# A change to a kernel

A Trainium2 kernel in raw Bass. Each change is traced through the code before it is run; then its result is given, and at the end why.

## The inputs

From the reference program:

~~~python
D_MODEL = 1024
BATCH = 1
SEQ = 512
DEPTH = 2
GRID_W = 64
CTX_LEN = 256
HEAD_DIM = 64
A_HEADS = D_MODEL // 128
A_KV_HEADS = A_HEADS // 4
A_GROUP = A_HEADS // A_KV_HEADS
B_HEADS = D_MODEL // 256
B_VDIM = 2 * HEAD_DIM
A_WIDTH = A_HEADS * HEAD_DIM
B_WIDTH = B_HEADS * B_VDIM
D_MIX = A_WIDTH + B_WIDTH
A_Q = A_HEADS * HEAD_DIM
A_KV = A_KV_HEADS * HEAD_DIM
B_QK = B_HEADS * 2 * HEAD_DIM
B_V = B_HEADS * B_VDIM
COL_SIZES = (A_Q, A_KV, A_KV, B_QK, B_QK, B_V)
D_IN = sum(COL_SIZES)
D_FF = ((8 * D_MODEL // 3 + 127) // 128) * 128
CONV_W = 3
Q_BLOCK = 128
ROPE_THETA = 10000.0
EPS = 1e-6
kernel_name = "hybrid_gqa_diffattn_convffn_dit"
_drawn_inputs = setup_inputs
def setup_inputs(seed: int = 0) -> dict:
    key = jax.random.key(seed)
    ks = jax.random.split(key, 24)
    f32 = jnp.float32
    nrm = lambda k, shape, s: jax.random.normal(k, shape, f32) * s
    return {
        "x": nrm(ks[0], (BATCH, SEQ, D_MODEL), 1.0),
        "c": nrm(ks[1], (BATCH, D_MODEL), 1.0),
        "ctx": nrm(ks[2], (BATCH, CTX_LEN, D_MODEL), 1.0),
        "c_ctx": nrm(ks[3], (D_MODEL,), 1.0),
        "w_ada": nrm(ks[4], (DEPTH, D_MODEL, 6 * D_MODEL), 0.3 * D_MODEL ** -0.5),
        "b_ada": nrm(ks[5], (DEPTH, 6 * D_MODEL), 0.02),
        "g_attn": 1.0 + nrm(ks[6], (DEPTH, D_MODEL), 0.02),
        "w_in": nrm(ks[7], (DEPTH, D_MODEL, D_IN), D_MODEL ** -0.5),
        "g_qa": 1.0 + nrm(ks[8], (DEPTH, HEAD_DIM), 0.02),
        "g_ka": 1.0 + nrm(ks[9], (DEPTH, HEAD_DIM), 0.02),
        "lam_q1": nrm(ks[10], (DEPTH, HEAD_DIM), 0.1),
        "lam_k1": nrm(ks[11], (DEPTH, HEAD_DIM), 0.1),
        "lam_q2": nrm(ks[12], (DEPTH, HEAD_DIM), 0.1),
        "lam_k2": nrm(ks[13], (DEPTH, HEAD_DIM), 0.1),
        "g_sub": 1.0 + nrm(ks[14], (DEPTH, B_VDIM), 0.02),
        "w_o": nrm(ks[15], (DEPTH, D_MIX, D_MODEL), D_MIX ** -0.5),
        "g_ffn": 1.0 + nrm(ks[16], (DEPTH, D_MODEL), 0.02),
        "w_up": nrm(ks[17], (DEPTH, D_MODEL, 2 * D_FF), D_MODEL ** -0.5),
        "conv_w": nrm(ks[18], (DEPTH, CONV_W, 2 * D_FF), CONV_W ** -0.5),
        "conv_b": nrm(ks[19], (DEPTH, 2 * D_FF), 0.02),
        "w_down": nrm(ks[20], (DEPTH, D_FF, D_MODEL), D_FF ** -0.5),
        "g_final": 1.0 + nrm(ks[21], (D_MODEL,), 0.02),
    }
def setup_inputs(seed=0):
    import zlib
    import numpy as np
    out = dict(_drawn_inputs(seed))
    spreads = {}
    factors = {'g_attn': 8.0,
     'g_qa': 8.0,
     'g_ka': 8.0,
     'lam_q1': 8.0,
     'lam_k1': 8.0,
     'lam_q2': 4.483,
     'lam_k2': 3.747,
     'g_sub': 8.0,
     'g_ffn': 8.0,
     'conv_b': 8.0,
     'g_final': 2.742}
    for name, (base, spread) in spreads.items():
        noise = np.random.default_rng([zlib.crc32(name.encode()), seed]).standard_normal(out[name].shape)
        drawn = base * np.exp(spread * noise) if base else spread * noise
        out[name] = __import__('jax').numpy.asarray(drawn.astype(out[name].dtype))
    for name, factor in factors.items():
        out[name] = (out[name] * factor).astype(out[name].dtype)
    return out
~~~

## The kernel

This version passes the check below. Parts that the changes do not touch are left out, as marked.

~~~python
import math
from contextlib import ExitStack
import concourse.bass as bass
from concourse import mybir
D = 1024
DEPTH = 2
SEQ, CTX = 512, 256
TOK = SEQ + CTX
GRID_W = 64
P = 128
HD = 64
KT = D // P
A_HEADS, A_KV, B_HEADS = D // 128, D // 512, D // 256
FF_TILES = ((8 * D // 3 + 127) // 128)
EPS = 1e-6
SCALE = HD ** -0.5
N_ADA = 6 * KT
UNIT = 1024
PARTS = [8, 8, FF_TILES - 16]
IN_TILES = 3 * A_HEADS // 4 + 3 * B_HEADS
FIRST_TILES = 2
B_TILE = 6
HEAD_ROWS = 2 * (B_TILE - 1)
LAYER_UNITS = IN_TILES + KT + 2 * FF_TILES + len(PARTS) * KT
N_UNITS = DEPTH * LAYER_UNITS
RAW, RING = 2, 4
PROBS = 8
TURNS = 2
K_STEP = {0: 2, 1: 4}
FIRST_ADA = 2 * KT
# ... lines 31 to 37 stand in the diff
S_GATTN = S_BADA + DEPTH * N_ADA
S_GFFN = S_GATTN + DEPTH * KT
S_GFIN = S_GFFN + DEPTH * KT
S_CONV = S_GFIN + KT
S_GSUB = S_CONV + DEPTH * 2 * FF_TILES * 4
S_GQ = S_GSUB + DEPTH
S_GK = S_GQ + DEPTH
S_SEL = S_GK + DEPTH
S_C = S_SEL + 5 * HEAD_ROWS
S_END = S_C + 2 * KT
LAM_COLS = DEPTH * 4 * HD
def token_groups(l):
    return [(0, SEQ), (SEQ, TOK)] if l < DEPTH - 1 else [(0, SEQ)]
def unit0(l):
    return l * LAYER_UNITS
def in_unit(l, u):
    return unit0(l) + u
def wo_unit(l):
    return unit0(l) + IN_TILES
def up_unit(l, part):
    return wo_unit(l) + KT + sum(2 * n + KT for n in PARTS[:part])
def down_unit(l, part):
    return up_unit(l, part) + 2 * PARTS[part]
def bank_of(c):
    return 2 * ((c % LAYER_UNITS - IN_TILES) % 4)
def unit_runs(a, b):
    runs = []
    while a < b:
        n = (b - a) // RING
        runs.append((a, RING, n) if n else (a, b - a, 1))
        a += runs[-1][1] * runs[-1][2]
    return runs
def evac_index(n):
    l, r = divmod(n, LAYER_UNITS)
    return l * (LAYER_UNITS - IN_TILES) + r - IN_TILES
def unit_kind(u):
    if u < B_TILE:
        return "kv"[u] if u < FIRST_TILES else "q"
    return "kvq"[(u - B_TILE) % 3]
def unit_groups(l, u):
    return token_groups(l) if unit_kind(u) == "q" else [(0, SEQ), (SEQ, TOK)]
def unit_banks(u):
    return {0: (0, 1), 1: (2, 3), 2: (4, 5), 3: (6, 7), 4: (0, 1), 5: (2, 3), 6: (0, 1)}.get(u, (7, 7))
def mixing_plan(l, counts):
    ops = []
# ... lines 83 to 89 left out
    for g, j, half in a_order:
        t0 = groups[g][0] + half * 256
        items.append(dict(kind="A", g=g, j=j, t0=t0, t1=t0 + 256, lanes=4))
# ... lines 93 to 116 left out
    for y in units:
# ... lines 118 to 120 left out
        else:
            w = windows[(u - B_TILE) // 3]
            at = spread(*w, 4)[(u - B_TILE) % 3:][:1] * 3
            step = (w[1] - w[0]) / 3
            at = [w[0] + step * ((u - B_TILE) % 3 + f) for f in (0, .5, 1)]
# ... lines 126 to 162 left out
    def rope(y):
        u = y["u"]
        before = rope_free.get(u < 12)
        y["temps"] = None
        if u >= 12 and not before:
            y["temps"] = [it for it in items if it["kind"] == "A"][-1]["S"][-1]
# ... lines 169 to 257 left out
    def home(y):
# ... lines 259 to 261 left out
        elif b == 1:
            last = [it for it in items if it["kind"] == "A" and it["j"] == 2][-1]
# ... lines 264 to 268 left out
    def attention(it):
# ... lines 270 to 339 left out
        for j, kt in enumerate(it["kt"]):
# ... lines 341 to 355 left out
            if j == 0:
                need += [prev_item["done"]] if prev_item else plan["FM"]
# ... lines 358 to 368 left out
        it["done"] = it["OC"]
        if not B:
            it["OA"] = op("DVE", "OA", .68, n + .9, [it["OC"]], it=it)
            it["done"] = it["OA"]
# ... lines 373 to 426 left out
def backbone(nc, x_in, cc_in, small_in, lam_in, tab_in, sel_in, first_in, ada_in, w_in, out, x_spill):
# ... lines 428 to 434 left out
    KB = 1024
    R_X = base
    R_H = R_X + 32 * KB
    R_QKV = R_H + 48 * KB
    R_O = R_QKV + 54 * KB
# ... lines 440 to 443 left out
    def place(name, shape, dt, offset):
        return nc.alloc_sbuf_tensor_at(name, shape, dt, offset=offset)
# ... lines 446 to 452 left out
    x_sb = place("x_sb", [P, KT, TOK], f32, R_X)
    p_sb = place("p_sb", [P, PROBS, TOK], f32, R_X)
    pt_hi = [place(f"pt_hi{i}", [P, SEQ], f32r, R_X + (24 + 4 * i) * KB) for i in range(TURNS)]
    pt_lo = [place(f"pt_lo{i}", [P, SEQ], f32r, R_X + (26 + 4 * i) * KB) for i in range(TURNS)]
    ka_hi = place("ka_hi", [P, TOK], f32r, R_QKV)
    ka_lo = place("ka_lo", [P, TOK], f32r, R_QKV + 3 * KB)
    va = place("va", [P, TOK // P, 2, 2, HD], f32r, R_QKV + 6 * KB)
    qa_hi = [place(f"qa_hi{j}", [P, TOK], f32r, R_QKV + (12 + 6 * j) * KB) for j in range(4)]
    qa_lo = [place(f"qa_lo{j}", [P, TOK], f32r, R_QKV + (15 + 6 * j) * KB) for j in range(4)]
    a_raw = [place(f"a_raw{u}", [P, TOK], f32, R_QKV + (36 + 3 * u) * KB) for u in range(B_TILE)]
    a_sq = [place(f"a_sq{i}", [P, TOK], f32, R_X + (12 + 3 * i) * KB) for i in range(2)]
    sel_rows = place("sel_rows", [HEAD_ROWS, 5, P], f32, R_X + 18 * KB)
    head_r = place("head_r", [HEAD_ROWS, TOK], f32, R_X + 20 * KB + 512)
    b_home = [36, 12, 36, 12]
    kb_hi = [place(f"kb_hi{b}", [P, TOK], f32r, R_QKV + (b_home[b] + 0) * KB) for b in range(B_HEADS)]
    kb_lo = [place(f"kb_lo{b}", [P, TOK], f32r, R_QKV + (b_home[b] + 3) * KB) for b in range(B_HEADS)]
    qb_hi = [place(f"qb_hi{b}", [P, TOK], f32r, R_QKV + (b_home[b] + 6) * KB) for b in range(B_HEADS)]
    qb_lo = [place(f"qb_lo{b}", [P, TOK], f32r, R_QKV + (b_home[b] + 9) * KB) for b in range(B_HEADS)]
    vb_hi = [place(f"vb_hi{b}", [P, TOK // P, P], f32r, R_QKV + (b_home[b] + 12) * KB) for b in range(B_HEADS)]
    vb_lo = [place(f"vb_lo{b}", [P, TOK // P, P], f32r, R_QKV + (b_home[b] + 15) * KB) for b in range(B_HEADS)]
    ptmp = [place(f"ptmp{i}", [P, TOK], f32, R_QKV + (30 + 3 * i) * KB) for i in range(2)]
    b_raw = [place(f"b_raw{i}", [P, TOK], f32, R_O + (18 + 3 * i) * KB) for i in range(2)]
    rope_at = [R_O + 12 * KB, R_QKV]
    straight = [place(f"straight{i}", [P, SEQ], f32, rope_at[i]) for i in range(2)]
    swapped = [place(f"swapped{i}", [P, SEQ], f32, rope_at[i] + 2 * KB) for i in range(2)]
    c_bc = place("c_bc", [P, 2, D], f32, R_X + 24 * KB)
    sqsum = place("sqsum", [P, TOK], f32, R_QKV + 48 * KB)
    h_hi = place("h_hi", [P, KT, TOK], f32r, R_H)
    h_lo = place("h_lo", [P, KT, TOK], f32r, R_H + 24 * KB)
    y_sb = place("y_sb", [P, KT, SEQ], f32, R_H)
    osq = place("osq", [P, 2, TOK], f32, R_QKV + 48 * KB)
    oh = place("oh", [P, KT, TOK], f32r, R_QKV)
    ol = place("ol", [P, KT, TOK], f32r, R_QKV + 24 * KB)
    a_hi = place("a_hi", [P, 8, TOK], f32r, R_QKV)
    a_lo = place("a_lo", [P, 8, TOK], f32r, R_QKV + 24 * KB)
    o_sb = place("o_sb", [P, KT, TOK], f32, R_O)
    conv_g = place("conv_g", [P, TOK], f32, R_O)
    conv_v = place("conv_v", [P, TOK], f32, R_O + 3 * KB)
    sqt = place("sqt", [P, 2, TOK], f32, R_O)
    ht = place("ht", [P, 2, TOK], f32, R_O + 6 * KB)
    ada_first = place("ada_first", [P, FIRST_ADA, D], f32, R_H)
    mod_row = place("mod_row", [2, FIRST_ADA * P], f32, R_QKV + 20 * KB)
    ada_b = [place(f"ada_b{i}", [P, D], f32, R_O + (14 + 4 * i) * KB) for i in range(2)]
    ada_junk = place("ada_junk", [P, D], bf16, R_O + 12 * KB)
# ... lines 497 to 502 stand in the diff
    w_lo = place("w_lo", [P, RING, UNIT], f32r, R_W + 24 * KB)
    tabs = place("tabs", [P, 2, SEQ], f32, R_TAB)
    sm = small("sm", [P, S_END])
    mod = small("mod", [P, 2, DEPTH * N_ADA])
    ada_sum = small("ada_sum", [P, 2, 4])
    gs1 = small("gs1", [P, 2, KT])
    gs2 = small("gs2", [P, 2, KT])
    silu_cols = small("silu_cols", [P, KT, 2])
    eps = small("eps", [P, 1])
    zero = small("zero", [P, 1])
    act_scrap = small("act_scrap", [P, 1])
    lamw = small("lamw", [P, 4])
    nlam = small("nlam", [P, DEPTH])
    gsub = small("gsub", [P, DEPTH])
    gq_scaled = small("gq_scaled", [P, DEPTH])
    nb = small("nb", [P, 8])
    rs = small("rs", [P, 8])
    ri = small("ri", [P, 8])
    rl = small("rl", [P, 8])
    n_sd = small("n_sd", [P, 24])
    n_r = small("n_r", [P, 24])
    assert at[0] <= nc.sbuf_usable_end, (at[0], nc.sbuf_usable_end)
# ... lines 525 to 530 stand in the diff
    def halves_of(y):
        u = y["u"]
        if u == 0:
            return ka_hi, ka_lo
        if u < B_TILE:
            return qa_hi[u - FIRST_TILES], qa_lo[u - FIRST_TILES]
        b = (u - B_TILE) // 3
        return (kb_hi[b], kb_lo[b]) if y["what"] == "k" else (qb_hi[b], qb_lo[b])
    ident = sm[:, S_IDENT:S_IDENT + P]
    ones = sm[:, S_ONES:S_ONES + P]
    ctx = ExitStack()
    with ctx:
        ps = ctx.enter_context(nc.psum_tensor("ps", [P, 8, 512], f32))
        def sem(name):
            return ctx.enter_context(nc.semaphore(name))
        small_loaded = sem("small_loaded")
        x_loaded = sem("x_loaded")
        c_loaded = sem("c_loaded")
        c_ready = sem("c_ready")
        silu_cols_done = sem("silu_cols_done")
        mod_row_done = sem("mod_row_done")
        mod_row_copied = sem("mod_row_copied")
        first_mod_done = sem("first_mod_done")
        ada_loaded = [sem("ada_loaded0"), sem("ada_loaded1")]
        first_ada_loaded = [sem(f"first_ada_loaded{i}") for i in range(FIRST_ADA // FIRST_GROUP)]
        ada_used = sem("ada_used")
        w_loaded = [sem("w_loaded0"), sem("w_loaded1")]
        w_hi_done = sem("w_hi_done")
        w_lo_done = sem("w_lo_done")
        unit_done = sem("unit_done")
        proj_done = sem("proj_done")
        proj_copied = sem("proj_copied")
        squared = sem("squared")
        swapped_done = sem("swapped_done")
        straight_done = sem("straight_done")
        swapped_scaled = sem("swapped_scaled")
        roped_done = sem("roped_done")
        head_ss_done = sem("head_ss_done")
        head_sd_done = sem("head_sd_done")
        head_r_done = sem("head_r_done")
        head_spread = sem("head_spread")
        head_normed = sem("head_normed")
        qk_hi_done = sem("qk_hi_done")
        qk_lo_done = sem("qk_lo_done")
# ... lines 575 to 579 left out
        mid_loaded = [sem(f"mid_loaded{i}") for i in range((MID_END - MID_ADA) // ADA_GROUP)]
# ... lines 581 to 618 left out
        class Steps:
            def __init__(self, eng, s):
                self.eng, self.s, self.n, self.i, self.per, self.k = eng, s, 0, 0, 0, 0
            def mark(self, ins):
                self.k += 1
                ins.then_inc(self.s, 1)
            def wait(self):
                self.eng.wait_ge(self.s, self.i * self.per + (self.n + self.k))
            def __call__(self, ins):
                self.mark(ins)
# ... lines 629 to 645 left out
        def wait_output(e, it):
            if it["kind"] == "A":
# ... lines 648 to 674 left out
        def _(sp):
# ... lines 676 to 679 left out
            def load_ada(c, i=0, first=False):
                if not first:
                    sp.wait_ge(ada_used, 4 * i + (c - 1))
                sp.dma_start(ada_place(c, i)[0][:, :], ada_in[4 * i + c, :, :]).then_inc(ada_loaded[c % 2], 16)
            def load_c(dst=c_bc):
                sp.dma_start(dst[:, :, :].rearrange("p a k -> p (a k)"),
                             cc_in.partition_broadcast(P)).then_inc(c_loaded, 16)
# ... lines 687 to 724 left out
            def load_mid(g):
                first = g * ADA_GROUP
                b = slice(first % MID_SLOTS, first % MID_SLOTS + ADA_GROUP)
                a = slice(MID_ADA + first, MID_ADA + first + ADA_GROUP)
                if first >= MID_SLOTS:
                    sp.wait_ge(ada_used, MID_ADA + first + ADA_GROUP - MID_SLOTS)
                sp.dma_start(ada_mid[:, b, :], ada_in[a, :, :].rearrange("a p k -> p a k")).then_inc(mid_loaded[g], 16)
            sp.wait_ge(proj_done, plans[0]["units"][-1]["P"][-1]["no"])
            n_mid = (MID_END - MID_ADA) // ADA_GROUP
            for g in range(MID_SLOTS // ADA_GROUP):
# ... lines 735 to 737 left out
            for d in range(RAW, KT):
                load_unit(wo_unit(0) + RING + d)
                if d < RAW + n_mid - MID_SLOTS // ADA_GROUP:
                    load_mid(MID_SLOTS // ADA_GROUP + d - RAW)
# ... lines 742 to 766 left out
        def _(pool):
# ... lines 768 to 780 left out
            def mixing(plan):
                for x in plan["order"]["POOL"]:
                    if x["kind"] == "WL":
                        split_unit(x["c"])
                    elif x["kind"] == "R1":
# ... lines 786 to 790 left out
                        elif y["temps"]:
                            for done in scores_done:
                                pool.wait_ge(done, y["temps"]["no"])
                        nc.gpsimd.tensor_tensor(straight[home][:, :], raw_of(y)[:, 0:SEQ], tabs[:, 0, :], ALU.mult) \
                            .then_inc(straight_done, 1)
                    elif x["kind"] == "R2":
# ... lines 797 to 799 left out
                        nc.gpsimd.tensor_tensor(swapped[home][:, :], swapped[home][:, :], tabs[:, 1, :], ALU.mult) \
                            .then_inc(swapped_scaled, 1)
                    else:
# ... lines 803 to 809 left out
                        nc.gpsimd.tensor_tensor(buf, buf, ri[:, r:r + 1].broadcast_to([P, k]),
                                                ALU.mult).then_inc(scaled_done, 1)
# ... lines 812 to 818 left out
        def _(pe):
# ... lines 820 to 851 left out
            def mixing(plan):
# ... lines 853 to 939 left out
                def values(x):
# ... lines 941 to 950 left out
                    if it["kind"] == "A":
# ... lines 952 to 1093 left out
        def _(act):
            A = nc.scalar.activation
            step = Steps(act, act_step)
            def unit_hi(c, i=0):
# ... lines 1098 to 1100 left out
                A(w_hi[:, c % RING, :], w_raw[:, c % RAW, :], ACT.Copy).then_inc(w_hi_done, 1)
            def stats_sd(s, cols, width, n):
# ... lines 1103 to 1108 left out
                A(n_sd[:, 0:cols], ps[:, 5, 0:cols], ACT.Sqrt, bias=eps[:, :], scale=1.0 / width).then_inc(sd_done, 1)
            def norm_hi(j):
# ... lines 1111 to 1114 left out
                stats_sd(("norm", j), n_tiles(groups), D, j)
                if j == len(norms) - 1:
                    return
                if j == 0:
                    for n in range(RAW, RING):
                        unit_hi(n)
                    for g in range(FIRST_ADA // FIRST_GROUP):
                        act.wait_ge(mod_row_done, g + 1)
                        width = FIRST_GROUP * P
                        A(mod_row[:, g * width:(g + 1) * width], ps[0:2, g, 0:width], ACT.Copy) \
                            .then_inc(mod_row_copied, 1)
                for k in range(KT):
                    for g, (t0, t1) in enumerate(groups):
                        n = hs + k * len(groups) + g
                        act.wait_ge(ht_done, n + 1)
                        A(h_hi[:, k, t0:t1], ht[:, k % 2, t0:t1], ACT.Identity,
                          bias=mod[:, g, l * N_ADA + sh + k:l * N_ADA + sh + k + 1]).then_inc(h_hi_done, 1)
            def sqrt_table():
                A(act_scrap[:, :], sm[:, 0:1], ACT.Sqrt)
            def square_x(d, j, groups, i=0):
                T = groups[-1][1]
                n = KT * j + d
                if not (isinstance(i, int) and n < 2):
                    act.wait_ge(sqsum_done, 4 * i + (n - 1))
                A(sqt[:, d % 2, 0:T], x_sb[:, 4 * i + d, 0:T], ACT.Square).then_inc(sq_done, 1)
            def mixing(plan):
                l, units = plan["l"], plan["units"]
                def evacuate(x):
# ... lines 1143 to 1151 left out
                    if y["what"] == "v" or (y["what"] == "k" and y["u"] >= B_TILE):
                        ins = A(dst, src, ACT.Copy)
                    elif y["u"] >= B_TILE:
                        ins = A(dst, src, ACT.Copy, scale=SCALE)
                    else:
                        gain = gq_scaled[:, l:l + 1] if y["what"] == "q" else sm[:, S_GK + l:S_GK + l + 1]
                        ins = A(dst, src, ACT.Identity, bias=zero[:, :], scale=gain)
                    ins.then_inc(proj_copied, 1)
                def square(x):
# ... lines 1161 to 1165 left out
                    A(a_sq[x["place"] % 2][:, t0:t1], ps[:, x["bank"], 0:t1 - t0], ACT.Square).then_inc(squared, 1)
                def high(x):
                    y = x["y"]
                    n = y["width"]
                    if y["u"] < B_TILE:
                        act.wait_ge(head_normed, y["FM"]["no"])
                        if y["u"] >= 4 and l == 0:
                            act.wait_ge(ada_used, 3 * KT)
# ... lines 1174 to 1177 left out
                    A(halves_of(y)[0][:, 0:n], raw_of(y)[:, 0:n], ACT.Copy).then_inc(qk_hi_done, 1)
# ... lines 1179 to 1188 left out
                def values_hi(x):
# ... lines 1190 to 1193 left out
                    if y["u"] < B_TILE:
                        ins = A(va[:, k0:k1, :, 0, :], src.rearrange("p (k m d) -> p k m d", m=2, d=HD), ACT.Copy)
                    else:
                        wait_home(y)
                        ins = A(vb_hi[(y["u"] - B_TILE) // 3][:, k0:k1, :], src.rearrange("p (k d) -> p k d", d=P), ACT.Copy)
                    ins.then_inc(v_hi_done, 1)
                def exponentials(x):
# ... lines 1201 to 1217 left out
                    A(dst, src, ACT.Exp, bias=nb[:, sid % 8:sid % 8 + 1],
                      accum_out=rs[:, sid % 8:sid % 8 + 1]).then_inc(exp_done, 1)
                def turned_hi(x):
# ... lines 1221 to 1225 left out
                    elif l == 0:
                        act.wait_ge(ada_used, 3 * KT)
                    A(pt_hi[tid % TURNS][:, 0:n], ps[:, 4 + tid % TURNS, 0:n], ACT.Copy).then_inc(pt_hi_done, 1)
                def output(x):
                    it, n = x["it"], x["it"]["cols"]
                    act.wait_ge(pv_done, x["V"]["no"])
                    if it["kind"] == "A":
                        r = slice(HD * (it["j"] % 2), HD * (it["j"] % 2) + HD)
                        dst = o_sb[r, it["j"] // 2:it["j"] // 2 + 3:2, it["t0"]:it["t1"]]
                        A(dst, ps[0:HD, 6, 0:n].rearrange("p (m t) -> p m t", m=2), ACT.Copy).then_inc(o_copied, 1)
                    else:
# ... lines 1237 to 1240 left out
                        A(o_sb[:, 4 + it["j"], it["t0"]:it["t1"]], ps[:, 6, 0:n], ACT.Copy).then_inc(o_copied, 1)
                for x in plan["order"]["ACT"]:
# ... lines 1243 to 1245 left out
                    elif kind == "SD":
                        act.wait_ge(head_ss_done, last_no(plan["ST"]))
                        src = ps[0:HEAD_ROWS, 4:6, :].rearrange("p a b -> p (a b)")[:, 0:TOK]
                        A(head_r[:, :], src, ACT.Sqrt, bias=eps[0:HEAD_ROWS, :], scale=1.0 / HD).then_inc(head_sd_done, 1)
# ... lines 1250 to 1252 left out
                        square(x)
                    elif kind == "HI":
                        high(x)
                    elif kind == "VH":
                        values_hi(x)
                    elif kind == "EX":
                        exponentials(x)
                    elif kind == "HT":
                        turned_hi(x)
                    else:
                        output(x)
            act.wait_ge(small_loaded, 32)
            A(silu_cols[:, :, :].rearrange("p k s -> p (k s)"), sm[:, S_C:S_C + 2 * KT], ACT.Silu) \
                .then_inc(silu_cols_done, 1)
            act.wait_ge(lam_sum, 1)
            A(lamw[:, :], lamw[:, :], ACT.Exp).then_inc(lam_exp, 1)
            sqrt_table()
            act.wait_ge(x_loaded, 16)
            for d in range(KT):
                square_x(d, 0, norms[0])
            for n in range(RAW):
                unit_hi(n)
            norm_hi(0)
            act.wait_ge(c_loaded, 16)
            A(c_bc[:, :, :], c_bc[:, :, :], ACT.Silu).then_inc(c_ready, 1)
            for l in range(DEPTH):
                groups = token_groups(l)
                T = groups[-1][1]
                mixing(plans[l])
                last_item = plans[l]["items"][-1]
                act.wait_ge(pv_done, last_item["V"][-1]["no"])
                if l == 0:
                    act.dma_start(x_sb[:, :, :], x_in).then_inc(x_loaded, 16)
                else:
                    act.wait_ge(x_spilled, 16)
                    act.dma_start(x_sb[:, :, 0:SEQ], x_spill).then_inc(x_loaded, 16)
                def output_hi(k):
                    for g, (t0, t1) in enumerate(groups):
                        A(oh[:, k, t0:t1], o_sb[:, k, t0:t1], ACT.Copy).then_inc(o_hi_done, 1)
                sqrt_table()
                act.wait_ge(o_copied, last_item["OC"]["no"])
                for b in range(B_HEADS):
                    if b >= 2:
                        act.wait_ge(ss_done, 1 + (B_HEADS + 2) * l + b - 1)
                    A(osq[:, b % 2, 0:T], o_sb[:, 4 + b, 0:T], ACT.Square).then_inc(osq_done, 1)
# ... lines 1298 to 1311 stand in the diff
                    square_x(d, 2 * l + 1, groups)
                norm_hi(2 * l + 1)
                for part, n in enumerate(PARTS):
                    pair0 = l * FF_TILES + sum(PARTS[:part])
                    A(act_scrap[:, :], sm[:, 0:1], ACT.Silu)
                    def pairs(i, part=part, pair0=pair0, groups=groups, T=T, l=l):
                        for half in range(2):
                            for gv, buf in enumerate((conv_g, conv_v)):
                                c = up_unit(l, part) + 2 * half + gv
                                wcol = S_CONV + (l * 2 * FF_TILES + gv * FF_TILES + sum(PARTS[:part]) + half) * 4
                                wait_unit(act, c, i)
                                act.wait_ge(a_lo_done, 2 * i + (pair0 + half + 1))
                                for g, (t0, t1) in enumerate(groups):
                                    ins = A(buf[:, t0:t1], ps[:, bank_of(c) + g, 0:t1 - t0], ACT.Identity,
                                            bias=sm[:, bass.ds(8 * i + (wcol + 3), 1)],
                                            scale=sm[:, bass.ds(8 * i + (wcol + 1), 1)])
                                ins.then_inc(conv_started, 1)
                                unit_hi(c + RING, i)
                            act.wait_ge(bank_read, 4 * i + (evac_index(up_unit(l, part) + 2 * half) + 1))
                            A(conv_g[:, 0:T], conv_g[:, 0:T], ACT.Silu).then_inc(silu_done, 1)
                            act.wait_ge(prod_done, 2 * i + (pair0 + half + 1))
                            A(a_hi[:, 2 * i + half, 0:T], conv_g[:, 0:T], ACT.Copy).then_inc(a_hi_done, 1)
                    step.loop(n // 2, 0, pairs)
                    last_part = part == len(PARTS) - 1
                    if last_part:
                        sqrt_table()
                    for d in range(KT):
                        c = down_unit(l, part) + d
                        if c + RING < N_UNITS:
                            unit_hi(c + RING)
                        if last_part:
                            act.wait_ge(bank_read, evac_index(c) + 1)
                            square_x(d, 2 * l + 2, norms[2 * l + 2])
                if l == 0:
                    act.wait_ge(bank_read, evac_index(down_unit(0, len(PARTS) - 1) + KT - 1) + 1)
                    act.dma_start(x_spill, x_sb[:, :, 0:SEQ]).then_inc(x_spilled, 16)
                norm_hi(2 * l + 2)
                if l == 0:
                    act.wait_ge(x_spilled, 16)
            for k in range(KT):
                act.wait_ge(y_done, k + 1)
                act.dma_start(out[:, k, :], y_sb[:, k, :]).then_inc(stored, 16)
            act.wait_ge(stored, 16 * KT)
        @block.vector
        def _(dve):
            V = nc.vector
            step = Steps(dve, dve_step)
            def ada_tile(c, streams, i, dst):
                buf, silu_c, junk = ada_place(c, i)
                if isinstance(i, int) and MID_ADA <= c < MID_END:
                    dve.wait_ge(mid_loaded[(c - MID_ADA) // ADA_GROUP], 16)
                    w = ada_mid[:, (c - MID_ADA) % MID_SLOTS, :]
                else:
                    loads = c - FIRST_ADA if c < MID_ADA else c - FIRST_ADA - (MID_END - MID_ADA)
                    dve.wait_ge(ada_loaded[c % 2], 32 * i + 16 * (loads // 2 + 1))
                    w = buf[:, :]
                if not isinstance(i, int) or c > 0:
                    dve.wait_ge(ada_used, 4 * i + c)
                for s in range(streams):
                    ins = V.tensor_tensor_reduce(junk[:, :], w, silu_c[:, s, :], 1.0, 0.0, ALU.mult, ALU.add,
                                                 dst(s))
                    if s == streams - 1:
                        ins.then_inc(ada_used, 1)
                    else:
                        step(ins)
# ... lines 1377 to 1382 stand in the diff
                    step(V.tensor_tensor(mod[:, s, a:b], mod[:, s, a:b], sm[:, S_BADA + a:S_BADA + b], ALU.add))
            def first_modulation():
                dve.wait_ge(first_mod_done, FIRST_ADA // FIRST_GROUP)
                for s in range(2):
                    src = ps[:, 4, 0:2 * FIRST_ADA].rearrange("p (c s) -> p c s", s=2)[:, :, s]
                    step(V.tensor_tensor(mod[:, s, 0:FIRST_ADA], src, sm[:, S_BADA:S_BADA + FIRST_ADA], ALU.add))
                V.memset(zero[:, :], 0.0).then_inc(ada_used, FIRST_ADA)
                norm_gains(gs1, KT, S_GATTN)
            def norm_gains(gs, scale_at, gain, streams=2):
                for s in range(streams):
                    step(V.scalar_tensor_tensor(gs[:, s, :], mod[:, s, scale_at:scale_at + KT], 1.0,
                                                sm[:, gain:gain + KT], ALU.add, ALU.mult))
            def stats_scales(s, cols, banks_of):
                no = stat_index(s) + 1
                dve.wait_ge(sd_done, no)
                V.reciprocal(n_r[:, 0:cols], n_sd[:, 0:cols]).then_inc(scales_done, 1)
            def add_squares(d, j, groups, i=0):
                T = groups[-1][1]
                dve.wait_ge(sq_done, 4 * i + (KT * j + d + 1))
                if not (isinstance(i, int) and d == 0):
                    dve.wait_ge(sqsum_done, KT * j + d)
                    V.tensor_tensor(sqsum[:, 0:T], sqsum[:, 0:T], sqt[:, d % 2, 0:T], ALU.add).then_inc(sqsum_done, 1)
                else:
                    V.tensor_copy(sqsum[:, 0:T], sqt[:, d % 2, 0:T]).then_inc(sqsum_done, 1)
            def norm(j):
                groups = norms[j]
                s = ("norm", j)
                nt = n_tiles(groups)
                _, hs = norm_counts(j)
                l = j // 2
                gs = gs1 if j % 2 == 0 else gs2
                sh = 0 if j % 2 == 0 else 3 * KT
                final = j == len(norms) - 1
                stats_scales(s, nt, None)
                if j == 0:
                    first_modulation()
                def lo(k, g):
                    t0, t1 = groups[g]
                    dve.wait_ge(h_hi_done, hs + k * len(groups) + g + 1)
                    V.scalar_tensor_tensor(h_lo[:, k, t0:t1], ht[:, k % 2, t0:t1], mod[:, g, l * N_ADA + sh + k:l * N_ADA + sh + k + 1],
                                           h_hi[:, k, t0:t1].bitcast(f32), ALU.add, ALU.subtract).then_inc(h_lo_done, 1)
                dve.wait_ge(spread_done, stat_base(s) + nt)
                for k in range(KT):
                    for g, (t0, t1) in enumerate(groups):
                        scale = sm[:, S_GFIN + k:S_GFIN + k + 1] if final else gs[:, g, k:k + 1]
                        if final:
                            dst, done = y_sb[:, k, t0:t1], y_done
                        else:
                            dst, done = ht[:, k % 2, t0:t1], ht_done
                            if k >= 2:
                                dve.wait_ge(h_lo_done, hs + (k - 2) * len(groups) + g + 1)
                        V.scalar_tensor_tensor(dst, x_sb[:, k, t0:t1], scale, ps[:, 6 + g, 0:t1 - t0],
                                               ALU.mult, ALU.mult).then_inc(done, 1)
# ... lines 1436 to 1441 left out
            def mixing(plan):
                l, units = plan["l"], plan["units"]
                def swap(x):
# ... lines 1445 to 1448 left out
                    elif y["temps"]:
                        for done in scores_done:
                            dve.wait_ge(done, y["temps"]["no"])
                    V.stream_shuffle(swapped[y["u"] >= 12][:, :], raw_of(y)[:, 0:SEQ],
                                     list(range(16, 32)) + list(range(16))).then_inc(swapped_done, 1)
                def roped(x):
# ... lines 1455 to 1458 left out
                    V.tensor_tensor(raw_of(y)[:, 0:SEQ], straight[home][:, :], swapped[home][:, :], ALU.add) \
                        .then_inc(roped_done, 1)
                def normed(x):
# ... lines 1462 to 1465 left out
                    for g, (t0, t1) in enumerate(y["groups"]):
                        ins = V.tensor_tensor(raw_of(y)[:, t0:t1], raw_of(y)[:, t0:t1],
                                              ps[:, y["SP"]["banks"][g], 0:t1 - t0], ALU.mult)
                    ins.then_inc(head_normed, 1)
# ... lines 1470 to 1501 left out
                def combine(x):
# ... lines 1503 to 1506 left out
                    step(V.tensor_scalar(rl[:, c], ri[:, c], nlam[:, l:l + 1], rs[:, first], ALU.mult, ALU.mult))
                    buf = p_sb[:, it["slots"][x["lane"]], 0:k]
                    V.scalar_tensor_tensor(buf, ptmp[x["tmp"]][:, 0:k], rl[:, c], buf, ALU.mult, ALU.add) \
# ... lines 1510 to 1516 left out
                def output_add(x):
# ... lines 1518 to 1521 left out
                    V.tensor_tensor(dst, ps[HD:P, 6, 0:n].rearrange("p (m t) -> p m t", m=2), dst, ALU.add) \
                        .then_inc(o_added, 1)
                for x in plan["order"]["DVE"]:
                    kind = x["kind"]
                    if kind == "ada":
                        if x["c"] == 2 * KT:
                            dve.wait_ge(c_ready, 1)
                        ada_straight(x["c"], x["c"] + 1)
# ... lines 1530 to 1538 left out
                    elif kind == "LO":
                        low(x)
                    elif kind == "VL":
                        values_lo(x)
                    elif kind == "MX":
                        maximum(x)
                    elif kind == "RC":
                        reciprocal(x)
                    elif kind == "CB":
                        combine(x)
                    elif kind == "LOT":
                        turned_lo(x)
                    else:
                        output_add(x)
            step.mark(V.memset(eps[:, :], EPS))
            V.memset(zero[:, :], 0.0).then_inc(a_lo_done, 1)
            dve.wait_ge(small_loaded, 32)
            for l in range(DEPTH):
                for n in range(2):
                    step(V.tensor_tensor_reduce(ht[:, 0, 0:HD],
                                                lamv[:, l, 2 * n, :], lamv[:, l, 2 * n + 1, :], 1.0, 0.0,
                                                ALU.mult, ALU.add, lamw[:, 2 * l + n:2 * l + n + 1]))
            V.tensor_scalar(gsub[:, 0:1], sm[:, S_GSUB:S_GSUB + 1], 1.0 - LAM_INIT[0], None, ALU.mult) \
                .then_inc(lam_sum, 1)
            step(V.tensor_scalar(gsub[:, 1:2], sm[:, S_GSUB + 1:S_GSUB + 2], 1.0 - LAM_INIT[1], None, ALU.mult))
            step(V.tensor_scalar(gq_scaled[:, :], sm[:, S_GQ:S_GQ + DEPTH], SCALE, None, ALU.mult))
            dve.wait_ge(lam_exp, 1)
            for l in range(DEPTH):
                step(V.tensor_tensor(nlam[:, l:l + 1], lamw[:, 2 * l + 1:2 * l + 2], lamw[:, 2 * l:2 * l + 1],
                                     ALU.subtract))
                step(V.tensor_scalar(nlam[:, l:l + 1], nlam[:, l:l + 1], -LAM_INIT[l], None, ALU.add))
            for d in range(KT):
                add_squares(d, 0, norms[0])
            norm(0)
            for l in range(DEPTH):
                groups = token_groups(l)
                T = groups[-1][1]
                nt = n_tiles(groups)
                mixing(plans[l])
                s = ("sub", l)
                def o_lo(k):
                    for g, (t0, t1) in enumerate(groups):
                        dve.wait_ge(o_hi_done, sub_oh[l] + k * len(groups) + g + 1)
                        V.tensor_tensor(ol[:, k, t0:t1], o_sb[:, k, t0:t1], oh[:, k, t0:t1].bitcast(f32),
                                        ALU.subtract).then_inc(o_lo_done, 1)
# ... lines 1584 to 1590 stand in the diff
                                                     ps[:, 6 + g, 0:t1 - t0], ALU.mult, ALU.mult)
                    ins.then_inc(o_normed, 1)
                    if b >= 1:
                        o_lo(4 + b - 1)
                o_lo(KT - 1)
                def update(c, gate, x_col):
                    wait_unit(dve, c)
                    for g, (t0, t1) in enumerate(groups):
                        xs = x_sb[:, x_col, t0:t1]
                        ins = V.scalar_tensor_tensor(xs, ps[:, bank_of(c) + g, 0:t1 - t0],
                                                     mod[:, g, l * N_ADA + gate + x_col:l * N_ADA + gate + x_col + 1],
                                                     xs, ALU.mult, ALU.add)
                    ins.then_inc(bank_read, 1)
# ... lines 1604 to 1619 stand in the diff
                    ada0 = 5 * KT + 2 * sum(PARTS[:part]) + (KT if part else 0)
                    def pairs(i, part=part, pair0=pair0, l=l, groups=groups, T=T, ada0=ada0):
                        for half in range(2):
                            for gv, buf in enumerate((conv_g, conv_v)):
                                c = up_unit(l, part) + 2 * half + gv
                                wcol = S_CONV + (l * 2 * FF_TILES + gv * FF_TILES + sum(PARTS[:part]) + half) * 4
                                dve.wait_ge(conv_started, 4 * i + (2 * (pair0 + half) + gv + 1))
                                for tap in range(2):
                                    w = wcol + 2 * tap
                                    for g, (t0, t1) in enumerate(groups):
                                        dst = buf[:, t0 + 1:t1] if tap == 0 else buf[:, t0:t1 - 1]
                                        n_ = t1 - t0
                                        src = ps[:, bank_of(c) + g, 0:n_ - 1] if tap == 0 else \
                                            ps[:, bank_of(c) + g, 1:n_]
                                        ins = V.scalar_tensor_tensor(dst, src, sm[:, bass.ds(8 * i + w, 1)], dst,
                                                                     ALU.mult, ALU.add)
                                        if tap == 0 or g < len(groups) - 1:
                                            step.mark(ins)
                                    if tap == 0:
                                        step.wait()
                                ins.then_inc(bank_read, 1)
                            dve.wait_ge(silu_done, 2 * i + (pair0 + half + 1))
                            dve.wait_ge(bank_read, 4 * i + (evac_index(c) + 1))
                            V.tensor_tensor(conv_g[:, 0:T], conv_g[:, 0:T], conv_v[:, 0:T], ALU.mult) \
                                .then_inc(prod_done, 1)
                            dve.wait_ge(a_hi_done, 2 * i + (pair0 + half + 1))
                            V.tensor_tensor(a_lo[:, 2 * i + half, 0:T], conv_g[:, 0:T],
                                            a_hi[:, 2 * i + half, 0:T].bitcast(f32), ALU.subtract).then_inc(a_lo_done, 1)
                            if l == 0:
                                for j in range(2):
                                    a = ada0 + 2 * half + j
                                    ada_tile(a, 2 if part == 0 else 1, i,
                                             lambda s: ada_sum[:, s, 2 * half + j:2 * half + j + 1])
                        if l == 0:
                            dve.wait_ge(ada_used, 4 * i + (ada0 + 4))
                            for s in range(2 if part == 0 else 1):
                                step(V.tensor_copy(mod[:, s, bass.ds(4 * i + ada0, 4)], ada_sum[:, s, :]))
                    per = 2 * 2 * (len(groups) + len(groups) - 1)
                    if l == 0:
                        per += 6 if part == 0 else 1
                    step.loop(n // 2, per, pairs)
                    if l == 0 and part == 0:
                        add_bias(5 * KT, N_ADA)
                    for d in range(KT):
                        c = down_unit(l, part) + d
                        update(c, 5 * KT, d)
                        if l == 0 and part == 0:
                            ada_straight(ada0 + 2 * n + d, ada0 + 2 * n + d + 1)
                        if part == len(PARTS) - 1:
                            add_squares(d, 2 * l + 2, norms[2 * l + 2])
                            if l == 0 and d % 2 == 1:
                                ada_straight(ada0 + 2 * n + d // 2, ada0 + 2 * n + d // 2 + 1, streams=1)
                if l == 0:
                    add_bias(N_ADA, N_ADA + 2 * KT)
                    add_bias(N_ADA + 2 * KT, 2 * N_ADA, streams=1)
                    norm_gains(gs1, N_ADA + KT, S_GATTN + KT)
                    norm_gains(gs2, N_ADA + 4 * KT, S_GFFN + KT, streams=1)
                norm(2 * l + 2)
_OUT_SHAPE = (P, KT, SEQ)
def kernel(x, c, ctx, c_ctx, w_ada, b_ada, g_attn, w_in, g_qa, g_ka, lam_q1, lam_k1, lam_q2, lam_k2,
# ... lines 1680 to 1706 left out
    sm[:, S_GATTN:S_GFFN] = feature_cols(g_attn).reshape(P, -1)
    sm[:, S_GFFN:S_GFIN] = feature_cols(g_ffn).reshape(P, -1)
# ... lines 1709 to 1723 left out
    ada = np.ascontiguousarray(np.asarray(w_ada).transpose(0, 2, 1).reshape(DEPTH * N_ADA, P, D))
# ... lines 1725 to 1754 left out
    return y.transpose(1, 0, 2).reshape(D, SEQ).T.reshape(1, SEQ, D)
~~~

## The check

Each version is built for the chip and then run in the instruction-level simulator with its race detector on. The run must end, and the outputs must be finite and agree with the reference within bounds. A version can fail by a data race, a semaphore race, a deadlock, NaN or inf, wrong values, a read of memory that it has not written, or a refusal by the build. The simulator fills memory that was never written with NaN and refuses most reads of bytes that still belong to an earlier tile.

## Change 1, to the kernel above

~~~diff
--- before.py
+++ after.py
@@ -31,7 +31,8 @@
 FIRST_GROUP = 4
 ADA_GROUP = 2
 MID_ADA, MID_END = 3 * KT, 5 * KT
-MID_SLOTS = 12
+MID_SLOTS = 10
+MID_EARLY = 8
 LAM_INIT = [0.8 - 0.6 * math.exp(-0.3 * l) for l in range(DEPTH)]
 S_IDENT, S_ONES = 0, 128
 S_BADA = 256
@@ -497,6 +498,7 @@
     ada_lead = [place(f"ada_lead{i}", [P, D], f32, R_QKV + (28 + 4 * i) * KB) for i in range(2)]
     junk_lead = place("junk_lead", [P, D], bf16, R_O + 16 * KB)
     ada_mid = place("ada_mid", [P, MID_SLOTS, D], f32, R_H)
+    junk_mid = place("junk_mid", [P, D], bf16, R_H + 4 * MID_SLOTS * KB)
     lamv = place("lamv", [P, DEPTH, 4, HD], f32, R_O)
     w_raw = place("w_raw", [P, RAW, UNIT], f32, R_W)
     w_hi = place("w_hi", [P, RING, UNIT], f32r, R_W + 8 * KB)
@@ -525,6 +527,8 @@
     def ada_place(c, i=0):
         if isinstance(i, int) and c < 3 * KT:
             return ada_lead[c % 2], c_bc, junk_lead
+        if isinstance(i, int) and c < MID_END:
+            return None, c_bc, junk_mid
         return ada_b[c % 2], c_bc, ada_junk
     def raw_of(y):
         return a_raw[y["u"]] if y["u"] < B_TILE else b_raw[y["u"] % 2]
@@ -1298,14 +1302,14 @@
                     if b >= 1:
                         output_hi(b - 1)
                 output_hi(B_HEADS - 1)
+                if l == 0:
+                    act.wait_ge(c_loaded, 32)
+                    A(c_bc[:, :, :], c_bc[:, :, :], ACT.Silu).then_inc(c_ready, 1)
+                    sqrt_table()
                 stats_sd(("sub", l), B_HEADS * n_tiles(groups), B_HEADS * 32, l)
                 for k in range(4, KT):
                     act.wait_ge(o_normed, sub_sq[l] + k - 3)
                     output_hi(k)
-                if l == 0:
-                    act.wait_ge(c_loaded, 32)
-                    A(c_bc[:, :, :], c_bc[:, :, :], ACT.Silu).then_inc(c_ready, 1)
-                    sqrt_table()
                 for d in range(KT):
                     act.wait_ge(bank_read, evac_index(wo_unit(l) + d) + 1)
                     unit_hi(wo_unit(l) + d + RING)
@@ -1377,6 +1381,15 @@
             def ada_straight(a, b, streams=2):
                 for c in range(a, b):
                     ada_tile(c, streams, 0, lambda s: mod[:, s, c:c + 1])
+            def ada_stream(c, s):
+                dve.wait_ge(mid_loaded[(c - MID_ADA) // ADA_GROUP], 16)
+                dve.wait_ge(ada_used, c)
+                ins = V.tensor_tensor_reduce(junk_mid[:, :], ada_mid[:, (c - MID_ADA) % MID_SLOTS, :], c_bc[:, s, :],
+                                             1.0, 0.0, ALU.mult, ALU.add, mod[:, s, c:c + 1])
+                if s == 1:
+                    ins.then_inc(ada_used, 1)
+                else:
+                    step(ins)
             def add_bias(a, b, streams=2):
                 dve.wait_ge(ada_used, b)
                 for s in range(streams):
@@ -1584,7 +1597,11 @@
                 for k in range(4):
                     o_lo(k)
                 stats_scales(s, B_HEADS * nt, None)
+                if l == 0:
+                    dve.wait_ge(c_ready, 2)
                 for b in range(B_HEADS):
+                    if l == 0:
+                        ada_stream(MID_ADA + b // 2, b % 2)
                     dve.wait_ge(spread_done, stat_base(s) + (b + 1) * nt)
                     for g, (t0, t1) in enumerate(groups):
                         ins = V.scalar_tensor_tensor(o_sb[:, 4 + b, t0:t1], o_sb[:, 4 + b, t0:t1], gsub[:, l:l + 1],
@@ -1604,16 +1621,17 @@
                 dve.wait_ge(x_loaded, 16 * (l + 2))
                 if l == 0:
                     add_bias(2 * KT, 3 * KT)
+                    ada_straight(MID_ADA + 2, MID_ADA + MID_EARLY)
                 for d in range(KT):
                     update(wo_unit(l) + d, 2 * KT, d)
+                    if l == 0:
+                        done = MID_ADA + MID_EARLY + 2 * d
+                        if done < MID_END:
+                            ada_straight(done, done + 2)
+                        if done + 2 == MID_END:
+                            add_bias(3 * KT, 5 * KT)
+                            norm_gains(gs2, 4 * KT, S_GFFN)
                     add_squares(d, 2 * l + 1, groups)
-                    if l == 0:
-                        if d == 0:
-                            dve.wait_ge(c_ready, 2)
-                        ada_straight(MID_ADA + 2 * d, MID_ADA + 2 * d + 2)
-                if l == 0:
-                    add_bias(3 * KT, 5 * KT)
-                    norm_gains(gs2, 4 * KT, S_GFFN)
                 norm(2 * l + 1)
                 for part, n in enumerate(PARTS):
                     pair0 = l * FF_TILES + sum(PARTS[:part])
~~~

### Trace

**1. The diff, hunk by hunk.**
- Constants: `MID_SLOTS` 12 to 10, new `MID_EARLY = 8`. Touches the `ada_mid` slots and the SP loads.
- Placement: `junk_mid`, bf16 [P, 1024], at R_H + 40 KB.
- `ada_place`: tiles c below 40 with integer `i` now return `None, c_bc, junk_mid`. Tiles below 24 still return earlier.
- ACT: the second Silu of `c_bc` (c_loaded 32, c_ready) and its `sqrt_table()` move before `stats_sd(("sub", l))`.
- DVE: new `ada_stream(c, s)`, using mid_loaded, ada_used, `mod` and the step semaphore.
- DVE sub-norm: a c_ready 2 wait, then four `ada_stream` calls.
- DVE output projection: tiles 26 to 31 run before `update(0)`, two more run after each of updates 0 to 3, and the bias and gains move to d = 3.

**2. Space in R_H.** `ada_mid` takes 10 × 4 KB = 40 KB, so it covers R_H+0 to R_H+40 KB. `junk_mid` takes 2 KB, R_H+40 to R_H+42 KB. The region is 48 KB (`R_QKV = R_H + 48 * KB` less the base), so nothing spills over. `h_lo` covers R_H+24 to R_H+48 KB and shares those bytes.

**3. Can the first `junk_mid` write hit `h_lo` while PE still reads it?** The first write is `ada_stream(24, 0)`, after `dve.wait_ge(mid_loaded[0], 16)`. SP issues that load after `sp.wait_ge(proj_done, plans[0]["units"][-1]["P"][-1]["no"])`. The chain is last projection, SP, DMA, DVE. The Trainium skill on TensorE says that matmuls complete in program order, so earlier projection reads are finished too. The twelve-slot buffer relied on the same wait for these bytes. The chain closes the overlap.

**4. Why a new junk buffer, and is it really used?** `ada_junk` sits at R_O+12 KB, inside `o_sb` (R_O+0 to R_O+24 KB), which is live during the sub-norm. `ada_stream` names `junk_mid`, and `ada_straight` passes i = 0, so `ada_place` gives `junk_mid` for 26 to 39. The `None` buffer is not dereferenced in `ada_tile`, because `MID_ADA <= c < MID_END` picks `ada_mid`; `buf[:, :]` is in the other branch. `load_ada` would fail on `None` if called for 24 to 39. The calls are left out, but the count `c - FIRST_ADA - (MID_END - MID_ADA)` shows that these sixteen tiles are not among the `ada_loaded` transfers.

**5. Slot reuse with ten slots.** n_mid = 16 / 2 = 8 groups. The preload issues g = 0 to 4 into slots 0 to 9, without an `ada_used` wait since first < 10. Then `d < 2 + 8 - 5 = 5` gives d = 2, 3, 4 with g = 5, 6, 7.
- g = 5: first 10, slots 0 and 1, waits ada_used 24+10+2-10 = 26, after tiles 24 and 25.
- g = 6: slots 2 and 3, waits 28, after 26 and 27.
- g = 7: slots 4 and 5, waits 30, after 28 and 29.

The readers use `(c - MID_ADA) % MID_SLOTS`: tile 34 reads slot 0, tile 39 reads slot 5. No slice wraps, since 10 is even. Every group is loaded once and its old contents are consumed first.

**6. `ada_used` across the split streams.** It stands at 24 after mixing (tiles 16 to 23).
- b=0: c=24, s=0, waits 24, step.
- b=1: c=24, s=1, waits 24, raises it to 25.
- b=2: c=25, s=0, waits 25, step.
- b=3: c=25, s=1, raises it to 26.

`ada_tile(26)` waits for 26. Are the two junk writes of one tile ordered? That rests on `step(ins)` waiting as well as marking. `__call__` begins with `self.mark(ins)` and its next line is left out. Elsewhere `step` separates dependent operations such as the two `nlam` writes, while `step.mark` followed by `step.wait()` is the spelled-out form in the loop, so the call includes the wait. SP's wait for 26 therefore covers the s=0 reads too.

**7. Does c_ready 2 come in time, and is there a cycle?** ACT now does `output_hi(3)`, waits c_loaded 32, runs Silu, then `stats_sd`. DVE waits sd_done, then c_ready 2, both after ACT work that does not need the streams. c_loaded 32 comes from SP's second `load_c`, whose call is left out. What precedes it visibly is `proj_done` and the unconditional mid loads. The buffer at R_X+24 KB must be free of `pt_hi` and `pt_lo`, whose last use ends with the final PV, already waited by ACT. No printed line makes that load depend on the sub statistics or `o_normed`; this remains the one unseen dependency.

**8. Do the later mid loads deadlock with the output projection?** Before `update(0)`, DVE needs groups 1 to 3, all preloaded. Trip d=0: `update(0)`, tiles 32 and 33 from group 4, preloaded. Trip d=1: `update(1)`, tiles 34 and 35 need group 5. SP issues it after `load_unit(wo+6)`, whose raw slot needs wo+4 split; ACT starts that split after bank_read of update 0. Trip d=2: group 6 follows `load_unit(wo+7)`, needing wo+5 split, after update 1. Trip d=3: group 7 follows wo+8, needing wo+6 split, after update 2. Each load depends only on earlier updates. ACT's `square_x` before those splits needs `sqsum_done` of at most the squares two trips back, also already issued. The chain advances.

**9. Coverage and ordering of `mod`.** Tiles 24, 25, 26 to 31, then 32/33, 34/35, 36/37, 38/39: all sixteen. At d=3, done = 38 and done+2 = 40, so `add_bias(24, 40)` waits ada_used 40, adds once, and `norm_gains(gs2, 32, ...)` reads biased values. At d=4, done = 40 meets neither condition. Gate columns 16 to 23 are biased before `update(0)`, whose wait for 24 is already met. `norm(1)` reads shift 24 to 31 and gs2 later.

**10. Early release of R_O and R_H.** A wait for ada_used 39, as in `load_ada(40)`, can now pass after update 3 instead of update 7. That transfer writes `ada_b[0]` at R_O+14 to R_O+18 KB, over `o_sb`. Its last readers are `output_hi` and `o_lo`; PE needs every `oh` and `ol` block for even the first output tile, and DVE has waited for that tile. `sqt` is R_O+0 to R_O+6 KB and `ht` R_O+6 to R_O+12 KB, so both are clear. In R_H, ACT's first `h_hi` write follows `ht_done`, and DVE waited ada_used 40 before that. Writing `h_lo` over `junk_mid` follows the same wait.

**11. Operands and numerics.** `ada_stream` has the form of the existing reduce: fp32 SBUF inputs from partition 0, bf16 junk, fp32 [P, 1] accumulator. No PSUM is touched, so spread banks 6 and 7 gain no user. The moved Silu is followed by `sqrt_table()`, and `stats_sd` itself issues Sqrt. Silu is applied once per loaded `c_bc`. The values are those of the earlier order.

**12. Weighing.** No fault follows from the printed lines. The riskiest new access is the `junk_mid` write over the tail of `h_lo`, closed by the `mid_loaded` wait behind SP's `proj_done` wait. The residual risk is the unseen placement of the second `load_c`. The forecast is a pass.

Verdict before the run: it passes the check (chance of passing: 86 in 100).

### Result

The version passed the check. It also gave the right result on a Trainium2 chip.

## Why change 1 passed

A near version read memory that it had not written, or went out of bounds:

~~~text
RuntimeError: Attempt to read data for sbuf tensor o_sb_118 (id: 75) accessed memory that's potentially conflicting with
  - ada_junk_127 (line 446, 
~~~

From that version to this one:

~~~diff
--- before.py
+++ after.py
@@ -32,5 +32,5 @@
 ADA_GROUP = 2
 MID_ADA, MID_END = 3 * KT, 5 * KT
-MID_SLOTS = 12
+MID_SLOTS = 10
 MID_EARLY = 8
 LAM_INIT = [0.8 - 0.6 * math.exp(-0.3 * l) for l in range(DEPTH)]
@@ -499,4 +499,5 @@
     junk_lead = place("junk_lead", [P, D], bf16, R_O + 16 * KB)
     ada_mid = place("ada_mid", [P, MID_SLOTS, D], f32, R_H)
+    junk_mid = place("junk_mid", [P, D], bf16, R_H + 4 * MID_SLOTS * KB)
     lamv = place("lamv", [P, DEPTH, 4, HD], f32, R_O)
     w_raw = place("w_raw", [P, RAW, UNIT], f32, R_W)
@@ -527,4 +528,6 @@
         if isinstance(i, int) and c < 3 * KT:
             return ada_lead[c % 2], c_bc, junk_lead
+        if isinstance(i, int) and c < MID_END:
+            return None, c_bc, junk_mid
         return ada_b[c % 2], c_bc, ada_junk
     def raw_of(y):
@@ -1382,5 +1385,5 @@
                 dve.wait_ge(mid_loaded[(c - MID_ADA) // ADA_GROUP], 16)
                 dve.wait_ge(ada_used, c)
-                ins = V.tensor_tensor_reduce(ada_junk[:, :], ada_mid[:, (c - MID_ADA) % MID_SLOTS, :], c_bc[:, s, :],
+                ins = V.tensor_tensor_reduce(junk_mid[:, :], ada_mid[:, (c - MID_ADA) % MID_SLOTS, :], c_bc[:, s, :],
                                              1.0, 0.0, ALU.mult, ALU.add, mod[:, s, c:c + 1])
                 if s == 1:
~~~

The easiest place to break was the throwaway output of `ada_stream`. `o_sb` is [P, 8, 768] fp32 at R_O, 24 KB, with 3 KB per block. `ada_junk` is 2 KB at R_O+12 KB, so it lies in `o_sb[:, 4]`, the block that `b = 0` is about to normalise.

The near version wrote `ada_junk[:, :]` from `ada_stream`, ahead of that read. Its message names a read of `o_sb` conflicting with `ada_junk`. The reading instruction is not printed; likely it is the `scalar_tensor_tensor` on `o_sb[:, 4 + b, t0:t1]`. A wait could not have helped, since the bytes were needed afterwards.

Here `junk_mid` takes the write. Ten slots use 40 KB of R_H, so it sits at R_H+40 to R_H+42 KB. With twelve slots the buffer would have filled all 48 KB. Those bytes belonged to `h_lo`, whose projection reads end before the mid loads, through `sp.wait_ge(proj_done, ...)` and then `mid_loaded`.

In the kernel before the change these tiles also wrote `ada_junk`, but `ada_straight` came after `o_lo(KT - 1)`, which follows the last `output_hi`, so `o_sb` was dead. The rule comes from the message and the check's description: the simulator refuses most reads of bytes that another tensor has since overwritten. This version also gave the right result on a chip.

The trace in hindsight. Step 4 decided it: it placed `ada_junk` inside the live `o_sb` and showed that both `ada_stream` and the integer-`i` tiles now use `junk_mid`. Steps 2 and 3 closed the new home. 

Step 6 rested on the left-out line of `__call__` for the wait after the mark. Step 7 rested on the unseen second `load_c`, including what orders its write after the reads of `pt_hi` and `pt_lo`; the ACT wait on `pv_done` alone does not hold SP back. Step 10 took the call of `load_ada(40)`, which is not printed, as given. The passing run found no race or hang in these places, and the chip gave the right result, though neither shows the unseen lines.

To carry over. When a reduction with a discarded elementwise output is moved earlier, compute the byte range of that discarded output and check which tensor is still live there at the new position.
